# A change to a kernel

A Trainium2 kernel in Tile. Each change is traced through the code before it is run; then its result is given, and at the end why.

## The inputs

From the reference program:

~~~python
D_MODEL = 1024
BATCH = 1
SEQ = 1024
DEPTH = 2
DEC_BATCH = 8
DEC_SEQ = 8
PAST_LEN = 256
PAGE_SIZE = 128
N_A_LAYERS = DEPTH // 2
N_B_LAYERS = DEPTH - N_A_LAYERS
SSM_GROUP = 16
N_GROUPS = D_MODEL // SSM_GROUP
SSM_STATE = 64
SSM_CHUNK = 128
DT_MIN = 1e-3
DT_MAX = 1e-1
N_HEADS = 8
HEAD_DIM = 64
V_DIM = 2 * HEAD_DIM
QK_WIDTH = N_HEADS * 2 * HEAD_DIM
V_WIDTH = N_HEADS * V_DIM
D_FF = 2816
CONV_W = 3
Q_BLOCK = 128
NORM_EPS = 1e-6
kernel_name = 'yoco_s5_diffattn_convffn_step'
~~~

The reference program's inputs, by name, type and shape:

~~~text
x_prompt: float32 [1, 1024, 1024]
x_sample: float32 [8, 8, 1024]
state_ssm_re: float32 [1, 8, 64, 64]
state_ssm_im: float32 [1, 8, 64, 64]
state_conv: float32 [2, 8, 2, 5632]
cache_k: float32 [20, 128, 8, 128]
cache_v: float32 [20, 128, 8, 128]
page_table: int32 [8, 2]
a_pre_g: float32 [1, 1024]
a_post_g: float32 [1, 1024]
ssm_lam_re: float32 [1, 64, 64]
ssm_lam_im: float32 [1, 64, 64]
ssm_log_dt: float32 [1, 64]
ssm_b_re: float32 [1, 64, 64, 16]
ssm_b_im: float32 [1, 64, 64, 16]
ssm_c_re: float32 [1, 64, 16, 64]
ssm_c_im: float32 [1, 64, 16, 64]
ssm_d: float32 [1, 1024]
glu_w: float32 [1, 1024, 2048]
kv_norm_g: float32 [1024]
w_k: float32 [1024, 1024]
w_v: float32 [1024, 1024]
b_pre_g: float32 [1, 1024]
b_post_g: float32 [1, 1024]
w_q: float32 [1, 1024, 1024]
lam_q1: float32 [1, 64]
lam_k1: float32 [1, 64]
lam_q2: float32 [1, 64]
lam_k2: float32 [1, 64]
sub_g: float32 [1, 128]
w_o: float32 [1, 1024, 1024]
f_pre_g: float32 [2, 1024]
f_post_g: float32 [2, 1024]
w_up: float32 [2, 1024, 5632]
conv_w: float32 [2, 3, 5632]
conv_b: float32 [2, 5632]
w_down: float32 [2, 2816, 1024]
~~~

## The kernel

This version passes the check below. Parts that the changes do not touch are left out, as marked.

~~~python
import math
from contextlib import ExitStack
import concourse.bass as bass
import concourse.tile as tile
from concourse import mybir
from concourse.bass import ds, ts
from concourse.masks import make_identity
from concourse._compat import with_exitstack
F32 = mybir.dt.float32
BF16 = mybir.dt.bfloat16
F32R = mybir.dt.float32r
I32 = mybir.dt.int32
AF = mybir.ActivationFunctionType
ALU = mybir.AluOpType
AX = mybir.AxisListType
PSUM = bass.MemoryType.PSUM
DRAM = bass.MemoryType.DRAM
P = 128
D = 1024
KT = D // P
SEQ = 1024
NB = 8
NQ = 8
TS = NB * NQ
T = SEQ + TS
NTT = SEQ // P
G = 64
C = 16
S = 64
L = 8
NCH = SEQ // L
NU = NCH + NB
FF = 2816
F2 = 2 * FF
NF = FF // P
NH = 8
HD = 64
VD = 128
PAST = 256
EPS = 1e-6
LAM_INIT = 0.8 - 0.6 * math.exp(-0.3 * 1)
MAGIC = 12582912.0
RSQ_MAGIC = float(0x5F3759DF - (1 << 22) - (1 << 30))
TWO_PI = 6.283185
HALF_PI = 1.5707963
TG = SEQ + 10 * NB
def bc(ap, axis, n):
    a = ap.unsqueeze(axis)
    shp = list(a.shape)
    shp[axis] = n
    return a.broadcast_to(shp)
def consts():
    import numpy as np
    r = np.arange(P)
    h, j, q = r // 16, (r // 8) % 2, r % 8
    rows = np.stack([8.0 * 2.0 ** -(h + 1.0), q, j == 0, j == 1], axis=1).astype(np.float32)
    sel = ((h * NQ + q)[:, None] == np.arange(NH * NQ)[None, :]).astype(np.float32)
    return {"c_rows": rows, "c_sel": sel}
@with_exitstack
def trunk_kernel(ctx, tc, I, O):
    nc = tc.nc
    V = nc.vector
    A = nc.scalar
    PE = nc.tensor
    GP = nc.gpsimd
    uid = [0]
    def nm(s):
        uid[0] += 1
        return f"{s}_{uid[0]}"
    cpool = ctx.enter_context(tc.tile_pool(name="cpool", bufs=1))
    pspool = ctx.enter_context(tc.tile_pool(name="pspool", bufs=1, space=PSUM))
    dpool = ctx.enter_context(tc.tile_pool(name="dpool", bufs=1, space=DRAM))
    xpool = ctx.enter_context(tc.tile_pool(name="xpool", bufs=1, side="right"))
    def psum(tag="mm"):
        return pspool.tile([P, 512], F32, tag=tag, name=nm(tag), bufs=5 if tag == "mm" else 3)
    def psum_t():
        return psum("tr")
    def ctile(shape, tag, dtype=F32):
        return cpool.tile(shape, dtype, tag=tag, name=tag)
# ... lines 80 to 83 left out
    x1d = dpool.tile([T, D], F32, tag="x1d", name="x1d")
    zsd = dpool.tile([24, 96, P], F32, tag="zsd", name="zsd")
    def flat(t, n=512):
        return t[:, 0:n]
    def rstd_from(pool, ss, n, parts, tag, n_mean=D, bufs=None, pre=None, aside=False):
        kw = {"bufs": bufs} if bufs else {}
        v = pool.tile([P, n], F32, tag=tag + "v", name=nm("rv"), **kw)
        s = pool.tile([P, n], F32, tag=tag + "s", name=nm("rs"), **kw)
        r = pool.tile([P, n], F32, tag=tag + "r", name=nm("rr"), **kw)
# ... lines 93 to 110 left out
    xh = xpool.tile([P, KT, T], F32R, tag="xT_hi", name="xT_hi")
    xl = xpool.tile([P, KT, T], F32R, tag="xT_lo", name="xT_lo")
    def split_evac(hi_ap, lo_ap, ps_ap, scale=None):
        if scale is None:
            A.copy(hi_ap, ps_ap)
            V.tensor_tensor(lo_ap, ps_ap, hi_ap.bitcast(F32), ALU.subtract)
        else:
            A.mul(hi_ap, ps_ap, scale)
            V.scalar_tensor_tensor(lo_ap, ps_ap, scale, hi_ap.bitcast(F32), op0=ALU.mult, op1=ALU.subtract)
    def pexp(pool, out, x, shape, tag):
        def pt(shp, t, dtype=F32):
            return pool.tile(shp, dtype, tag=t, name=nm(t))
# ... lines 123 to 128 left out
        V.tensor_scalar(n, xc, 1.4426950408889634, MAGIC, op0=ALU.mult, op1=ALU.add)
        V.tensor_scalar(n, n, MAGIC, None, op0=ALU.subtract)
# ... lines 131 to 135 left out
        V.tensor_scalar(p2, n, 127.0, 8388608.0, op0=ALU.add, op1=ALU.mult)
        V.scalar_tensor_tensor(out, q, 1.0, p2.bitcast(F32), op0=ALU.add, op1=ALU.mult)
    def s5(then):
        with ExitStack() as c5:
            c5l = ExitStack()
            small = c5.enter_context(tc.tile_pool(name="s5small", bufs=1, side="right"))
            keep = c5l.enter_context(tc.tile_pool(name="s5keep", bufs=1))
            def kt_(shape, tag):
                return (keep if tag in ("Dt", "Yt") else small).tile(shape, F32, tag=tag, name=tag)
            xp = I["x_prompt"][0].rearrange("(k j) d -> k j d", j=L)
            xq = I["x_sample"]
            xsd = dpool.tile([TS, D], F32, tag="xsd", name="xsd")
            def smp(w):
                gw = P // NB * C
                return xsd[:, w * gw : (w + 1) * gw].rearrange("(b j) (g c) -> g b j c", j=L, c=C)
# ... lines 151 to 157 left out
            PH = kt_([P, 4, 8], "PH")
# ... lines 159 to 165 left out
            with tc.tile_pool(name="s5prep", bufs=1, reuse_waits="tile") as pr:
                def pt(shape, tag, dtype=F32):
                    return pr.tile(shape, dtype, tag=tag, name=tag)
# ... lines 169 to 183 left out
                xj = [pr.tile([P, D], F32, tag="xj", name=nm("xj"), bufs=4) for _ in range(4)]
# ... lines 185 to 195 left out
                for j in range(L):
                    if j >= 4:
                        xj.append(pr.tile([P, D], F32, tag="xj", name=nm("xj"), bufs=4))
# ... lines 199 to 250 left out
                R = pt([G, 10, S], "R")
# ... lines 252 to 288 left out
                NT = pt([G, 4, L, 2, S], "NT")
# ... lines 290 to 308 left out
                EX = pt([G, 4, 2, S], "EX")
# ... lines 310 to 366 left out
            bp = c5l.enter_context(tc.tile_pool(name="s5blk", bufs=2, reuse_waits="tile"))
            up = c5l.enter_context(tc.tile_pool(name="s5unit", bufs=2, reuse_waits="tile"))
            BG = 8
            NBK = G // BG
            NE = NCH + 1
# ... lines 372 to 374 left out
            def bt_(tag, bufs=None):
                return bp.tile([P, BG, P], F32, tag=tag, name=nm(tag), **({"bufs": bufs} if bufs else {}))
            M1s = [bt_(f"M1{i}", 1) for i in range(2)]
            Rs = [up.tile([P, 3, NE], F32, tag=f"R{i}", name=f"R{i}", bufs=1) for i in range(3)]
# ... lines 379 to 410 left out
            def load(b):
                zk = bp.tile([P, L, P], F32, tag="zk", name=nm("zk"), bufs=3)
                nc.sync.dma_start(zk, xp[:, :, b * P : (b + 1) * P])
                blocks[b] = [zk]
            def scale(b):
                xg = bt_("xg")
                zk = blocks[b][0]
                blocks[b].append(xg)
                for j in range(L):
                    A.mul(v4(xg)[:, :, j], zk[:, j].rearrange("p (g c) -> p g c", c=C), rs[:, j : j + 1])
                    if j % 4 == 3:
                        yield
            def tables(b):
                gs = slice(b * BG, (b + 1) * BG)
                def tb(w):
                    return Dt[:, w, :, gs].rearrange("p j g -> p g j").unsqueeze(3).broadcast_to([P, BG, L, C])
                def yb(w):
                    return Yt[:, w, gs].unsqueeze(2).broadcast_to([P, BG, L, C])
# ... lines 429 to 444 left out
            def lags(b):
# ... lines 446 to 455 left out
                dd = bp.tile([C, BG, C], F32, tag="dd", name=nm("dd"), bufs=1)
# ... lines 457 to 461 left out
            def ut(tag, w=P, bufs=2):
                return up.tile([P, 3, w], F32, tag=tag, name=nm(tag), bufs=bufs)
# ... lines 464 to 483 left out
            def states(k):
                b, u0, nu = units[k]
                U, M2, za = live[k]
                ps, pw = psum(), psum()
                for i in range(nu):
                    PE.matmul(ps[:, i * NU : (i + 1) * NU], M2[:, i, 0:P], U[:, i], start=True, stop=True)
                for i in range(nu):
                    PE.matmul(pw[:, i * P : (i + 1) * P], M2[:, i, 64 : 64 + P], U[:, i, NB:NU], start=True, stop=True)
                live[k] = U, za, ps, pw
            def factors(k):
                g0, nu = units[k][0] * BG + units[k][1], units[k][2]
                A.copy(Rs[k % 3][:, 0:nu, 1:NCH], bc(r8[:, g0 : g0 + nu], 2, NCH - 1))
            def scan(k):
                b, u0, nu = units[k]
                U, za, ps, pw = live[k]
                R = Rs[k % 3]
# ... lines 500 to 510 left out
                E = ut("E", NE)
# ... lines 512 to 517 left out
            def out(k):
                b, u0, nu = units[k]
                zk, xg, gn, cl, cw = blocks[b]
                M1 = M1s[b % 2]
                U, cE, sE = live.pop(k)
                g0 = b * BG + u0
                ps = psum()
# ... lines 525 to 537 left out
            def gelu(k):
                b, u0, nu = units[k]
                zk, ps = blocks[b][0], live.pop(k)
                A.activation(zk[:, :, u0 * C : (u0 + nu) * C].rearrange("p t (u c) -> p u t c", c=C),
                             ps[:, 0 : nu * P].rearrange("p (u t c) -> p u t c", t=L, c=C),
                             AF.Gelu_apprx_tanh)
                zs = up.tile([P, P], F32, tag="zs", name=nm("zs"))
                A.activation(zs[0 : 32 * nu], ps[0 : 32 * nu, 3 * P : 4 * P], AF.Gelu_apprx_tanh)
                nc.sync.dma_start(zsd[k, 0 : 32 * nu], zs[0 : 32 * nu])
            def z_out(b):
                zk = blocks.pop(b)[0]
                pz = [psum_t(), psum()]
                for jh in range(2):
# ... lines 551 to 563 left out
            with tc.manual_schedule():
                def run(*gs):
                    for g in gs:
                        next(g, None)
# ... lines 568 to 579 left out
                for k in range(-1, nun):
                    b, i = k // 3, k % 3
                    if k + 2 < nun:
                        turn(k + 2)
                    zo = z_out(b - 1) if i == b % 2 and b > 0 else iter(())
                    run(zo)
                    if k >= 0:
                        out(k)
                    if i == 1 and b + 1 < NBK:
                        lag = lags(b + 1)
                        run(lag)
# ... lines 591 to 597 left out
                    if k + 2 < nun:
                        factors(k + 2)
                    if i == b % 2 and b > 0 and b + 2 < NBK:
                        load(b + 2)
                    if i == 1 and b + 1 < NBK:
                        run(lag)
                        if b + 2 < NBK:
                            tab = tables(b + 2)
                            run(tab)
                            if b % 2 == 0:
                                ang = angles(b // 2 + 1)
                                run(ang)
                    if i == 2 and b + 2 < NBK:
                        sca = scale(b + 2)
                        run(sca, tab)
                        if b % 2 == 0:
                            run(ang)
                    if i == 0 and b + 1 < NBK:
                        run(sca, tab)
                for _ in z_out(NBK - 1):
# ... lines 618 to 625 left out
            wim = ps[0:G, S:P]
            q = slice(0, G)
            V.tensor_tensor(fs[:, 0], wre, lf[q, 0], ALU.mult)
            V.tensor_tensor(ft[:, 0], wim, lf[q, 1], ALU.mult)
# ... lines 630 to 651 left out
    wstack = ExitStack()
    pools = {}
    ORDER = [NTT] + list(range(NTT))
    ORDER_U = [0, 3, 1, 4, 2, 5, 6, NTT, 7]
    ORDER_O = [NTT, 0, 3, 1, 4, 2, 5, 6, 7]
    EARLY, LATE = ORDER_O[:5], ORDER_O[5:]
    def open_w():
        pools["w"] = wstack.enter_context(tc.tile_pool(name="wpool", bufs=1, reuse_waits="tile"))
    def open_dense():
        if "w" not in pools:
            open_w()
        pools["ph"] = wstack.enter_context(tc.tile_pool(name="phase", bufs=1, reuse_waits="tile"))
    def close_dense():
        wstack.close()
        pools.clear()
    NWX = 11
    def wslot(name, dtype=F32):
        c = pools["wc"] = (pools.get("wc", -1) + 1) % NWX
        return pools["w"].tile([P, 1024], dtype, tag=f"wx{c}", name=nm(name), bufs=1)
    def load_w(parts, gains=None):
        wp = pools["w"]
        raw = wp.tile([P, 1024], F32, tag="raw", name=nm("raw"), bufs=2)
        hi, lo = wslot("whi", F32R), wslot("wlo", F32R)
        for view, src in parts:
            nc.sync.dma_start(view(raw), src)
        if gains is not None:
            n = gains.shape[1]
            rv = raw.rearrange("p (n w) -> p n w", n=n)
            GP.tensor_tensor(rv, rv, bc(gains, 2, 1024 // n), ALU.mult)
        A.copy(hi, raw)
        V.tensor_tensor(lo, raw, hi.bitcast(F32), ALU.subtract)
        return hi, lo
    NACC, NGR = 14, 5
    def slot(tag, shape=None, dtype=F32):
        al = {"gx": "acc", "post": "acc", "junk": "gr"}
        shp, bufs = {"acc": ([P, 2 + SEQ + NB * 10], NACC), "gx": ([P, 4, 2 * P], NACC), "gr": ([P, 512], NGR),
                     "xr": ([P, D], 2), "junk": ([P, D], NGR), "post": ([P, D], NACC),
                     "cvo": ([P, 4, 18], 2), "cpar": ([P, 2 * NF, 20], 1), "ss": ([P, 1], 4)}[tag]
        tag = al.get(tag, tag)
        return pools["ph"].tile(shape or shp, dtype, tag=tag, name=nm(tag), bufs=bufs)
    def mm3(out, lh, ll, rh, rl, start, stop, skip=False):
        kw = {"skip_group_check": True} if skip else {}
        PE.matmul(out, lh, rh, start=start, stop=False, **kw)
        PE.matmul(out, lh, rl, start=False, stop=False, **kw)
        PE.matmul(out, ll, rh, start=False, stop=stop, **kw)
    def tokens(tt):
        return (tt * P, P) if tt < NTT else (SEQ, TS)
    def row_bcast(src):
        t = slot("post")
        nc.sync.dma_start(t, src.partition_broadcast(P))
        return t
    def square_sum(y, n):
        junk = slot("junk", dtype=BF16)
        ss = slot("ss")
        A.activation(junk[0:n, 0 : y.shape[1]], y, AF.Square, accum_out=ss[0:n])
        return ss[0:n]
    sums = {}
    def part(y, tt, post, cs):
        n = tokens(tt)[1]
        ss = square_sum(y, n)
        if tt in sums:
            p = sums[tt]
            V.scalar_tensor_tensor(p, ss, -0.5 / D, p, op0=ALU.mult, op1=ALU.add)
        else:
            p = sums[tt] = pools["ph"].tile([P, 1], F32, tag=f"pre{tt}", name=nm("pre"), bufs=1)[0:n]
            V.tensor_scalar(p, ss, -0.5 / D, -0.5 * EPS, op0=ALU.mult, op1=ALU.add)
        V.tensor_tensor(y, y, post[0:n, cs], ALU.mult)
    def tail_a(y, tt, post, xsrc, xdst, last=False, rest=slice(0, D), aside=False):
        t0, n = tokens(tt)
        xr = slot("xr")
        nc.sync.dma_start(xr[0:n], xsrc(tt))
        halves = (slice(512, D), slice(0, 512)) if last else (slice(0, D),)
        ss = square_sum(y[:, rest], n)
        for hs in halves if last else (rest,):
            V.tensor_tensor(y[:, hs], y[:, hs], post[0:n, hs], ALU.mult)
        r = rstd_from(pools["ph"], ss, 1, n, "n1", bufs=4, pre=sums.pop(tt, None), aside=aside)
        for hs in halves:
            V.scalar_tensor_tensor(y[:, hs], y[:, hs], r[0:n], xr[0:n, hs], op0=ALU.mult, op1=ALU.add)
            nc.sync.dma_start(xdst(tt)[:, hs], y[:, hs])
    def tail_n(y, tt, aside, gain=None):
        n = tokens(tt)[1]
        r = rstd_from(pools["ph"], square_sum(y, n), 1, n, "n1", bufs=4, aside=aside)
        if gain is None:
            A.mul(y, y, r[0:n])
        else:
            V.scalar_tensor_tensor(y, y, r[0:n], gain[0:n], op0=ALU.mult, op1=ALU.mult)
    def transposed(y, n):
        ps = psum_t()
        m = y.shape[1] // P
        for c in range(m):
            PE.transpose(ps[:, c * n : (c + 1) * n], y[:, c * P : (c + 1) * P], ident[0:n, 0:n])
        return ps[:, 0 : m * n].rearrange("p (c t) -> p c t", c=m)
    def tail_b(y, tt, scale=None):
        t0, n = tokens(tt)
        for h in range(2):
            split_evac(xh[:, 4 * h : 4 * h + 4, t0 : t0 + n], xl[:, 4 * h : 4 * h + 4, t0 : t0 + n],
                       transposed(y[:, 512 * h : 512 * h + 512], n), scale)
    HT = 384
    class Combos:
        def __init__(self):
            self.tiles = [slot("acc", [P, 3, HT], F32R) for _ in range(8)]
        def view(self, s, part, kt, n=1):
            t, a = divmod(4 * s + kt, 3)
            return self.tiles[4 * part + t][:, a : a + n]
        def rhs(self, s, kt):
            return [self.view(s, part, kt)[:, 0] for part in range(2)]
        def store(self, s, t, c0):
            k = 0
            while k < 4:
                n = min(3 - (4 * s + k) % 3, 4 - k)
                hi, lo = [self.view(s, part, k, n)[:, :, c0 : c0 + P] for part in range(2)]
                split_evac(hi, lo, t[:, k : k + n])
                k += n
        def pair(self, ya, yb, tt):
            t0 = tt * P
            tr = lambda y: transposed(y, P)
            t1, t2, t3, t4 = [slot("gr") for _ in range(4)]
            a, b = slice(0, 512), slice(512, D)
            V.tensor_tensor(t1, yb[:, a], ya[:, a], ALU.subtract)
            V.tensor_tensor(t3, yb[:, b], yb[:, a], ALU.subtract)
# ... lines 772 to 777 left out
    class Tail:
        def __init__(self):
            self.n, self.q, self.combos, self.gain, self.lag = [], [], None, None, 2
        def add(self, y, tt, *a, aside=False, **kw):
            tail_a(y, tt, *a, aside=aside, **kw)
            self.norm()
            self.n.append((y, tt, aside))
            if len(self.q) > self.lag:
                self.pop()
        def norm(self):
            for a in self.n:
                tail_n(*a, self.gain)
            self.q += [a[:2] for a in self.n]
            self.n = []
        def pop(self):
            if self.q:
                y, tt = self.q.pop(0)
                if self.combos and HT <= tt * P < 2 * HT:
                    self.combos.pair(self.first, y, tt)
                else:
                    tail_b(y, tt)
                    self.first = y
    tail = Tail()
    def x_in(tt):
        t0, n = tokens(tt)
        return I["x_prompt"][0, t0 : t0 + n] if tt < NTT else I["x_sample"].rearrange("b q d -> (b q) d")
    def x_out(tt):
        t0, n = tokens(tt)
        return O["y_prompt"][0, t0 : t0 + n] if tt < NTT else O["y_sample"].rearrange("b q d -> (b q) d")
    def x_scr(buf):
        def f(tt):
            t0, n = tokens(tt)
            return buf[t0 : t0 + n]
        return f
    def sample_pair(t=None):
        t = slot("gx", [P, KT, 2 * TS], F32R) if t is None else t
        A.copy(t[:, :, 0:TS], xh[:, :, SEQ:T].bitcast(F32))
        V.tensor_copy(t[:, :, TS : 2 * TS], xl[:, :, SEQ:T].bitcast(F32))
        return t
    def tok_mm(tt, units, xsx):
        t0, n = tokens(tt)
        ps = psum()
        for kt in range(KT):
            wh, wl = (u[:, kt % 2] for u in units[kt // 2])
            if n == P:
                mm3(ps, xh[:, kt, t0 : t0 + n], xl[:, kt, t0 : t0 + n], wh, wl, kt == 0, kt == KT - 1)
            else:
                PE.matmul(ps, xsx[:, kt], wh, start=kt == 0, stop=False)
                PE.matmul(ps, xsx[:, kt], wl, start=False, stop=kt == KT - 1)
        return ps
    def half_units(wsrc, half, gains=lambda k2: None):
        wv = wsrc.rearrange("(kt p) f -> p kt f", p=P)
        u3 = lambda t: t.rearrange("p (k f) -> p k f", f=512)
        hs = slice(half * 512, half * 512 + 512)
        units = []
        for k2 in range(KT // 2):
            hi, lo = load_w([(u3, wv[:, 2 * k2 : 2 * k2 + 2, hs])], gains(k2))
            units.append((u3(hi), u3(lo)))
        return units
    def fold_sample(dst, ps, t=None):
        t = slot("gr") if t is None else t
        A.copy(t[0:TS], ps[TS : 2 * TS])
        V.tensor_tensor(dst, ps[0:TS], t[0:TS], ALU.add)
    def glu_units(q):
        wv = I["glu_w"][0].rearrange("(kt p) f -> p kt f", p=P)
        u4 = lambda t: t.rearrange("p (k s f) -> p k s f", k=2, s=2)
        u3 = lambda t: t.rearrange("p (k f) -> p k f", k=2)
        us = []
        for k2 in range(KT // 2):
            hi, lo = load_w([(lambda r, s=s: u4(r)[:, :, s],
                              wv[:, 2 * k2 : 2 * k2 + 2, s * D + q * 256 : s * D + (q + 1) * 256])
                             for s in range(2)])
            us.append((u3(hi), u3(lo)))
        return us
    def glu(ws):
        zt = slot("acc")[0:TS, 0:D]
        zv = zt.rearrange("r (b g c) -> r b g c", g=8, c=16)
        for u in range(3):
            for j in range(min(3, 8 - 3 * u)):
                zs = zsd.rearrange("(b u) r w -> u r b w", u=3)[u, 32 * j : 32 * j + NB]
                nc.sync.dma_start(zv[:, :, 3 * u + j], zs.rearrange("s b (t c) -> (s t) b c", c=16))
        post = row_bcast(I["a_post_g"][0])
        tail.gain = row_bcast(I["f_pre_g"][0])
        ao = {}
        for q, tts, end in ((0, ORDER_U, ()), (1, ORDER_U, ()), (2, EARLY, ()), (3, ORDER_O, EARLY), (2, LATE, LATE)):
            if q or end:
                ws = glu_units(q)
            qs_ = slice(q * 256, (q + 1) * 256)
            for tt in tts:
                t0, n = tokens(tt)
                if tt in EARLY and q == 0 or tt in LATE and end is LATE:
                    ao[tt] = slot("acc")
                if end is LATE:
                    for cs in (slice(0, 512), slice(768, D)):
                        nc.sync.dma_start(ao[tt][:, cs], aod[t0 : t0 + n, cs])
                if q == 0 and tt == ORDER_U[4]:
                    tail_b(zt, NTT)
                    xsx = sample_pair()
                ps = tok_mm(tt, ws, None if n == P else xsx)
                if n < P:
                    g = slot("gr")[0:n]
                    fold_sample(g, ps)
                else:
                    g = ps
                sg = slot("gr")[0:n]
                A.activation(sg[:, 0:256], g[:, 256:512], AF.Sigmoid)
                yq = ao[tt][0:n, qs_] if tt in ao else sg[:, 256:512]
                V.tensor_tensor(yq, g[:, 0:256], sg[:, 0:256], ALU.mult)
                if tt in end:
                    if tt == 0:
                        tail.combos = Combos()
                    tail.add(ao[tt][0:n, 0:D], tt, post, x_in, x_scr(x1d), rest=qs_, aside=tt in EARLY)
                else:
                    part(yq, tt, post, qs_)
                    if tt in LATE:
                        nc.sync.dma_start(aod[t0 : t0 + n, qs_], yq)
                        tail.norm()
                        tail.pop()
            if q == 0:
                conv_params(0)
                lam_column(cpool)
        tail.norm()
    NPAR = 20
    NCV = 18
    LORD = (NTT, 0, 2, 4, 6)
    def conv_params(i):
        cpar = slot("cpar")
        pools["cpar"] = cpar
        for q in range(6):
            fq = min(8, 2 * NF - 8 * q)
            fs = slice(q * 8 * P, (q * 8 + fq) * P)
            rows = slot("xr")
            nc.sync.dma_start(rows[0:3, 0 : fq * P], I["conv_w"][i, :, fs])
            nc.sync.dma_start(rows[3:4, 0 : fq * P], I["conv_b"][i : i + 1, fs])
# ... lines 912 to 918 left out
    def ffn_up(i, down):
        cp = pools["cpar"]
        tail.gain = None
        wv = I["w_up"][i].rearrange("(kt p) f -> p kt f", p=P)
# ... lines 923 to 925 left out
        def inputs(f):
            raws, hbs = [], []
            for s in range(2):
                raw = pools["w"].tile([P, 1024], F32, tag="raw", name=nm("raw"), bufs=2)
                rv = u3(raw)
                nc.sync.dma_start(rv, wv[:, :, s * FF + f * P : s * FF + (f + 1) * P])
                raws.append(rv)
            a11, a12, a21, a22 = [r[:, 4 * k : 4 * k + 4] for r in raws for k in range(2)]
            s12, s34 = u3(slot("xr")), u3(slot("xr"))
            s1, s2, s3, s4 = [t[:, 4 * k : 4 * k + 4] for t in (s12, s34) for k in range(2)]
            V.tensor_tensor(s1, a21, a22, ALU.add)
# ... lines 937 to 944 left out
            for s in range(2):
                hb = slot("acc")
                hs = hb[:, 2 + SEQ :].rearrange("p (b r) -> p b r", r=10)
                GP.memset(hb[:, 0:2], 0.0)
                GP.tensor_copy(hs[:, :, 0:2], cp[:, s * NF + f, 4:NPAR].rearrange("p (b r) -> p b r", r=2))
                hbs.append(hb)
            st[f] = ws, hbs, []
        def prod(ps, w, k0, rhs, start):
            for k in range(4):
                rh, rl = rhs(k)
                mm3(ps[:, 0:HT], w[0][:, k0 + k], w[1][:, k0 + k], rh, rl, start and k == 0, k == 3, True)
        def x(k0, t0):
            return lambda k: (xh[:, k0 + k, t0 : t0 + HT], xl[:, k0 + k, t0 : t0 + HT])
        NAHEAD = 1
        def first(f):
            (wg, w12, w34, wv_), (hg, hv), _ = st[f]
            lo, hi = slice(2, 2 + HT), slice(2 + HT, 2 + 2 * HT)
            p1, p2, p3 = psum(), psum(), psum()
            v1, v2, v3 = [t[:, 0:HT] for t in (p1, p2, p3)]
# ... lines 964 to 984 left out
            yield
        def rest(f, s):
            ws, hbs, _ = st[f]
            hi, lo = ws[3 * s]
            hb = hbs[s]
            n0, wd = 2 * HT, T - 2 * HT
            hs = hb[:, 2 + SEQ :].rearrange("p (b r) -> p b r", r=10)
            ps = psum()
            for kt in range(KT):
                mm3(ps[:, 0:wd], hi[:, kt], lo[:, kt], xh[:, kt, n0:T], xl[:, kt, n0:T], kt == 0, kt == KT - 1)
            wp = SEQ - n0
            A.copy(hb[:, 2 + n0 : 2 + SEQ], ps[:, 0:wp])
            A.copy(hs[:, :, 2:10], ps[:, wp:wd].rearrange("p (b q) -> p b q", q=NQ))
        def conv(f, s):
            _, hbs, hcs = st[f]
            if s == 0 and f % 2 == 0:
                cvos[f] = slot("cvo")
            cvo = cvos[f - f % 2]
            ft = s * NF + f
            hb = hbs[s]
            hs = hb[:, 2 + SEQ :].rearrange("p (b r) -> p b r", r=10)
            hc = slot("acc")[:, 0:TG]
            A.activation(hc, hb[:, 2 : 2 + TG], AF.Identity, bias=cp[:, ft, 3:4], scale=cp[:, ft, 2:3])
            for tap in (1, 0):
# ... lines 1009 to 1011 left out
            GP.tensor_copy(co[:, 0:2], hb[:, SEQ : SEQ + 2])
            GP.tensor_copy(co[:, 2:NCV].rearrange("p (b r) -> p b r", r=2), hs[:, :, 8:10])
            if s == 0:
                A.activation(hc, hc, AF.Gelu_apprx_tanh)
            hcs.append(hc)
        def outputs(f):
            hcs = st.pop(f)[2]
            V.tensor_tensor(hcs[1], hcs[0], hcs[1], ALU.mult)
            nc.sync.dma_start(gd[f, :, 0:TG], hcs[1])
            if f % 2 == 1:
                cvo = cvos.pop(f - 1)
                ps = psum_t()
                for j in range(4):
                    PE.transpose(ps[0:NCV, j * P : (j + 1) * P], cvo[:, j], ident)
                cr = slot("gr")
                A.copy(cr[0:NCV], ps[0:NCV])
                crv = cr.rearrange("r (s f) -> r s f", s=2)
                fs = slice((f - 1) * P, (f + 1) * P)
                nc.sync.dma_start(O["conv_prompt"][i, 0].rearrange("r (s f) -> r s f", s=2)[:, :, fs], crv[0:2])
                nc.sync.dma_start(O["conv_sample"][i].rearrange("b r (s f) -> (b r) s f", s=2)[:, :, fs],
# ... lines 1032 to 1034 left out
        for _ in range(3):
            next(g)
            tail.pop()
        while tail.q:
            tail.pop()
        for s in range(2):
            rest(0, s)
            conv(0, s)
        outputs(0)
        for f in range(NAHEAD, NF):
# ... lines 1045 to 1047 left out
            for s, _ in enumerate(first(f)):
                rest(f, s)
                conv(f, s)
            outputs(f)
        tail.combos = None
    class Down:
        WOP = ("b11", "t1", "t2", "b21", "b22", "t3", "t4")
        AOP = {"b11": 0, "b21": 1, "t4": 2, "t1": 3, "t2": 4, "t3": 5, "b22": 6}
        def __init__(self, i):
            self.wv = I["w_down"][i].rearrange("(f p) d -> p f d", p=P)
            last = i == 0
            self.plan = [("p", 0, 2)] + [("s", f, 4) for f in (2, 6, 10, 14)] + [("p" if last else "s", 18, 4)]
            self.steps = []
            for c, (kind, f0, nf) in enumerate(self.plan):
                self.steps += [(c, tt) for tt in (ORDER if kind == "p" else LORD if c == len(self.plan) - 1 else (0, 2, 4, NTT, 6))]
            self.gx, self.ws, self.loads = {}, {}, {}
            fh, fl = [t.rearrange("p k t -> p (k t)") for t in (xh, xl)]
# ... lines 1065 to 1070 left out
        def weights(self, c):
# ... lines 1072 to 1079 left out
            for e in range(2):
                raw = [pools["w"].tile([P, 1024], F32, tag="raw", name=nm("raw"), bufs=2) for _ in range(2)]
                for k in range(2):
                    nc.sync.dma_start(raw[k], self.wv[:, f0 + 2 * e + k])
                t12, t34 = slot("xr"), slot("xr")
                v = {n: r[:, 512 * k : 512 * k + 512] for n, r, k in
                     (("b11", raw[0], 0), ("b12", raw[0], 1), ("b21", raw[1], 0), ("b22", raw[1], 1),
                      ("t1", t12, 0), ("t2", t12, 1), ("t3", t34, 0), ("t4", t34, 1))}
                dif = {"t1": ("b12", "b11"), "t2": ("b22", "t1"), "t3": ("b22", "b12"), "t4": ("b21", "t2")}
# ... lines 1089 to 1101 left out
        def load(self, c, n=99):
            if c < len(self.plan):
                if c not in self.loads:
                    self.loads[c] = self.weights(c)
                for _ in range(n):
                    if next(self.loads[c], 0) == 0:
                        break
        def piece(self):
            self.np = (self.np + 1) % 10
            return self.pc[self.np] if self.np < 7 else slot("acc", dtype=F32R)[:, 0:896]
        def upto(self, k):
            while self.staged <= min(k, len(self.steps) - 1):
                self.stage(self.staged)
                self.staged += 1
        def stage(self, k):
            c, tt = self.steps[k]
            kind, f0, nf = self.plan[c]
            t0, n = tokens(tt)
            if kind == "p" or tt == NTT:
                w = n if tt < NTT else 10 * NB
                if k == 1:
                    gr = self.gr0[:, 2 * P : 4 * P].rearrange("p (f t) -> p f t", f=2)
                else:
                    self.gr0 = gr = slot("xr" if k in (2, 3) else "gr")
                    gr = gr[:, 0 : nf * w].rearrange("p (f t) -> p f t", f=nf)
                if c:
                    gx = slot("gx", dtype=F32R)
                elif k < 2:
                    gx = slot("gr", [P, 2, 2 * P], F32R)
                else:
                    gx = self.first[(k + 1) % 3][:, 0 : 4 * P].rearrange("p (f t) -> p f t", f=2)
                if tt < NTT:
                    nc.sync.dma_start(gr, gd[f0 : f0 + nf, :, t0 : t0 + n].rearrange("f p t -> p f t"))
                    split_evac(gx[:, 0:nf, 0:n], gx[:, 0:nf, n : 2 * n], gr)
                else:
                    e = TG - 2 - SEQ
                    nc.sync.dma_start(gr[:, :, 0:e], gd[f0 : f0 + nf, :, SEQ + 2 : TG].rearrange("f p t -> p f t"))
                    q4 = lambda a, r: a.rearrange("p f (b q) -> p f b q", q=r)
                    split_evac(q4(gx[:, 0:nf, 0:n], NQ), q4(gx[:, 0:nf, n : 2 * n], NQ),
                               q4(gr, 10)[:, :, :, 0:NQ])
                self.gx[k] = gx
                return
            self.gx[k] = []
            for e in range(2):
                gr = slot("gr", [P, 2, 2 * P])
                nc.sync.dma_start(gr, gd[f0 + 2 * e : f0 + 2 * e + 2, :, t0 : t0 + 2 * P].rearrange("f p t -> p f t"))
                hi, lo = [self.piece().rearrange("p (o t) -> p o t", t=P) for _ in range(2)]
                sr = slot("gr").rearrange("p (o t) -> p o t", t=P)
                a11, a21, a12, a22 = [gr[:, f, P * h : P * h + P] for f in range(2) for h in range(2)]
                s1, s2, s3, s4 = [sr[:, o] for o in range(4)]
                GP.tensor_tensor(s1, a21, a22, ALU.add)
                GP.tensor_tensor(s2, s1, a11, ALU.subtract)
                GP.tensor_tensor(s3, a11, a21, ALU.subtract)
                GP.tensor_tensor(s4, a12, s2, ALU.subtract)
                split_evac(hi[:, 0:2], lo[:, 0:2], gr[:, :, 0:P])
                split_evac(hi[:, 2], lo[:, 2], a22)
                split_evac(hi[:, 3:7], lo[:, 3:7], sr)
                self.gx[k].append((hi, lo))
        def begin(self):
            self.load(0)
            self.upto(1)
    def ffn_down(dn, i, xsrc, xdst, norm):
        acc = {}
        post = [None]
        nch = len(dn.plan)
        def done(tt):
            n = tokens(tt)[1]
            y = acc[tt][0:n, 0:D]
            if n < P:
                u = slot("xr")
                A.copy(u[0:n], acc[tt][n : 2 * n, 0:D])
                V.tensor_tensor(y, y, u[0:n], ALU.add)
            if norm:
                tail.add(y, tt, post[0], xsrc, xdst)
            else:
                tail_a(y, tt, post[0], xsrc, xdst, tt == NTT - 1)
        def plain(k, c, tt):
            kind, f0, nf = dn.plan[c]
            n = tokens(tt)[1]
            if c == 0:
                acc[tt] = slot("acc")
            gx, ws = dn.gx.pop(k), dn.ws[c]
            pa = [psum(), psum()]
            for f in range(nf):
                wh, wl = ws[f]
                st, sp = f == 0, f == nf - 1
                if n == P:
                    seq = ((gx[:, f, 0:P], wh), (gx[:, f, 0:P], wl), (gx[:, f, P : 2 * P], wh))
                else:
                    seq = ((gx[:, f, 0 : 2 * n], wh), (gx[:, f, 0 : 2 * n], wl))
                for j, (lt, wt) in enumerate(seq):
                    for h in range(2):
                        PE.matmul(pa[h], lt, wt[:, h * 512 : (h + 1) * 512],
                                  start=st and j == 0, stop=sp and j == len(seq) - 1)
            for h in range(2):
                a = acc[tt][:, h * 512 : (h + 1) * 512]
                if c == 0:
                    A.copy(a, pa[h])
                else:
                    V.tensor_tensor(a, pa[h], a, ALU.add)
        def add(tt, h, ps):
            a = acc[tt][:, h * 512 : (h + 1) * 512]
            V.tensor_tensor(a, ps, a, ALU.add)
        def sample(k, c):
            gx, ws = dn.gx.pop(k), dn.ws[c]
            def prod(ps, o, w, start):
                for e in range(2):
                    for j in range(2):
                        PE.matmul(ps, gx[:, 2 * e + o, 0 : 2 * TS], ws[e, w][j], start=start and e + j == 0,
                                  stop=e + j == 2, skip_group_check=True)
            p1, p2 = psum(), psum()
            prod(p1, 0, "b11", True)
            add(NTT, 1, p1)
            prod(p2, 0, "t1", True)
            prod(p2, 1, "b22", False)
            add(NTT, 1, p2)
            prod(p1, 1, "b21", False)
            add(NTT, 0, p1)
        def pair(k, c, ta):
            gx, ws = dn.gx.pop(k), dn.ws[c]
            def prod(ps, w, start):
                for e in range(2):
                    (ah, al), (wh, wl) = gx[e], ws[e, w]
                    o = dn.AOP[w]
                    mm3(ps, ah[:, o], al[:, o], wh, wl, start and e == 0, e == 1, True)
            p1, p2 = psum(), psum()
            prod(p1, "b11", True)
            add(ta, 0, p1)
            yield
            prod(p2, "t1", True)
            add(ta + 1, 1, p2)
            yield
            yield
            prod(p1, "t2", False)
            add(ta, 1, p1)
            yield
            p3 = psum()
            prod(p3, "b21", True)
            add(ta, 0, p3)
            yield
            prod(p2, "b22", False)
            add(ta, 1, p2)
            yield
            prod(p1, "t3", False)
            add(ta + 1, 1, p1)
            yield
            prod(p1, "t4", False)
            add(ta + 1, 0, p1)
            yield
        rest, ends = [], []
        def flush():
            while rest:
                g, cn = rest.pop()
                next(g)
                dn.load(cn, 1)
        def finish():
            while ends:
                done(ends.pop(0))
        for k, (c, tt) in enumerate(dn.steps):
            kind, f0, nf = dn.plan[c]
            if c == nch - 1 and post[0] is None:
                post[0] = row_bcast(I["f_post_g"][i])
            if kind == "p":
                dn.upto(k + 2)
                plain(k, c, tt)
                flush()
                if c == 0:
                    dn.load(1, 2)
            elif tt == NTT:
                sample(k, c)
                flush()
                dn.upto(k + 1)
                finish()
            else:
                last = tt == 6
                g = pair(k, c, tt)
                for j in range(7):
                    if j == 2:
                        flush()
                        dn.upto(k + 1)
                        if not (norm is False and last):
                            finish()
                    next(g)
                    if last and j != 2:
                        dn.load(c + 1, 1)
                if not last:
                    dn.load(c + 1, 1 if norm and c == nch - 2 else (3, 2, 2)[tt // 2])
                rest.append((g, c + 1 if last else nch))
            if c == nch - 1:
                ends += [tt] if kind == "p" or tt == NTT else [tt, tt + 1]
                if kind == "p":
                    finish()
        flush()
        finish()
        tail.norm()
    def lam_column(lp):
        for t, src in ((kvgc, I["kv_norm_g"]), (bpgc, I["b_pre_g"][0])):
            g = slot("gr")
            nc.sync.dma_start(g[:, 0:KT], src.rearrange("(kt p) -> p kt", p=P))
            A.copy(t, g[:, 0:KT])
        pr_ = lp.tile([P, 2], F32, tag="lpr", name="lpr")
        for k in range(2):
            t = slot("gr")
            a, b = t[:, 0:HD], t[:, HD : 2 * HD]
            nc.sync.dma_start(a, I[f"lam_q{k + 1}"][0].partition_broadcast(P))
# ... lines 1307 to 1309 left out
        e = lp.tile([P, 2], F32, tag="le", name="le")
        pexp(lp, e, pr_, [P, 2], "lx")
        V.tensor_tensor(nlam, e[:, 1:2], e[:, 0:1], ALU.subtract)
        V.tensor_scalar(nlam, nlam, -LAM_INIT, None, op0=ALU.add)
        g = slot("gr")
        nc.sync.dma_start(g[:, 0:1], I["sub_g"][0].rearrange("(e o) -> e o", o=1))
        V.tensor_scalar(sgc, g[:, 0:1], 1.0 - LAM_INIT, None, op0=ALU.mult)
    NK = PAST + NQ
    class Samples:
        def __init__(self, pool):
            self.pool = pool
            t = self.t = lambda shape, tag, bufs=1: pool.tile(shape, F32, tag=tag, name=nm(tag), bufs=bufs)
            cst = t([P, 4], "cst")
            GP.dma_start(cst, I["c_rows"])
            cut = lambda w, *ns: [w[:, sum(ns[:i]) : sum(ns[: i + 1])] for i in range(len(ns))]
            bs, s0, s1, self.sel, self.sq, c0 = cut(slot("acc"), NK, NK, NK, NH * NQ, VD, TS)
            c1, *obs = cut(slot("acc"), TS, *[2 * VD] * 4)
            self.sts, self.cbs = (s0, s1), (c0, c1)
            self.obs = [o.rearrange("p (g e) -> p g e", e=VD) for o in obs]
# ... lines 1329 to 1337 left out
            self.pgt = pool.tile([1, NB * 2], I32, tag="pgt", name="pgt", bufs=1)
            GP.dma_start(self.pgt, I["page_table"].rearrange("b n -> (b n)").rearrange("(o x) -> o x", o=1))
            self.kT, self.st, self.w = {}, {}, {}
        def queries(self, qtok):
# ... lines 1342 to 1349 left out
            for j in range(2):
                s = slice(64 * j, 64 * j + 64)
                for hp in range(2):
                    c0 = hp * 16 + j * 8
                    for g in range(2):
                        A.copy(self.qb[g][s, :, hp::2, c0 : c0 + 8], pv[s, 4 * g : 4 * g + 4, hp::2])
        def new_keys(self):
            ks = slot("acc")[0:TS, 0:D]
            nc.sync.dma_start(ks, kd[SEQ:T])
            self.ksT = slot("cpar", [P, NH, TS])
            ps = psum_t()
            for h in range(NH):
                PE.transpose(ps[:, h * TS : (h + 1) * TS], ks[:, h * P : (h + 1) * P], ident[0:TS, 0:TS])
            V.tensor_copy(self.ksT, ps.rearrange("p (h t) -> p h t", t=TS))
        def page(self, cache, b, n):
            t = slot("acc")
            pg = nc.sync.value_load(self.pgt[0:1, 2 * b + n : 2 * b + n + 1], min_val=0,
                                    max_val=I["cache_k"].shape[0] - 1)
            nc.sync.dma_start(t[:, 0:D], I[cache][ds(pg, 1)].rearrange("o p h e -> (o p) (h e)"))
            return t
        def keys(self, b):
            kp = [self.page("cache_k", b, n) for n in range(2)]
            kT = [slot("acc", [P, 4, NK]) for _ in range(2)]
            for n in range(2):
                for hh in range(2):
# ... lines 1375 to 1383 left out
        def scores(self, b):
            kT = self.kT.pop(b)
            ps = psum()
            for hp in range(2):
# ... lines 1388 to 1400 left out
        def weights(self, b):
            st, cb = self.st.pop(b)
            ps = psum_t()
            for n in range(3):
                w = min(P, NK - n * P)
                PE.matmul(ps[0:w, n * TS : (n + 1) * TS], st[:, n * P : n * P + w], cb, start=True, stop=True)
            if b % 4 == 0:
                self.wt = slot("xr", [P, 4, 3, TS])
            wt = self.wt[:, b % 4]
            A.copy(wt[:, 0:2], ps[:, 0 : 2 * TS].rearrange("p (n t) -> p n t", t=TS))
            A.copy(wt[0:NQ, 2], ps[0:NQ, 2 * TS : 3 * TS])
            self.w[b] = wt
        def values(self, b):
            wt = self.w.pop(b)
            vp = [self.page("cache_v", b, n) for n in range(2)] + [slot("acc")]
            nc.sync.dma_start(vp[2][0:NQ, 0:D], vd[SEQ + b * NQ : SEQ + (b + 1) * NQ])
            ps = psum()
# ... lines 1418 to 1436 left out
    def kv_proj(sa):
# ... lines 1438 to 1445 left out
        u3 = lambda t: t.rearrange("p (k f) -> p k f", f=512)
        qtok = [slot("acc")[0:TS, 0:512] for _ in range(2)]
        def q_steps():
            for half in range(2):
                ps = psum()
                for k2 in range(KT // 2):
                    raw = pools["w"].tile([P, 1024], F32, tag="raw", name=nm("raw"), bufs=2)
                    hi, lo = slot("xr", dtype=F32R), slot("xr", dtype=F32R)
                    nc.sync.dma_start(u3(raw), wq[:, 2 * k2 : 2 * k2 + 2, half * 512 : half * 512 + 512])
                    split_evac(hi, lo, raw)
                    yield
                    for i in range(2):
# ... lines 1458 to 1463 left out
        for wname, oname, scr in (("w_k", "k", kd), ("w_v", "v", vd)):
            op = O[oname + "_prompt"][0].rearrange("t h e -> t (h e)")
            os_ = O[oname + "_sample"].rearrange("b q h e -> (b q) (h e)")
            for half in range(2):
                ws = half_units(I[wname], half, kvg)
                hs = slice(half * 512, half * 512 + 512)
                for tt in ORDER:
                    t0, n = tokens(tt)
                    ps = tok_mm(tt, ws, xsx)
                    o = slot("gr")
                    if n == P:
                        A.copy(o, ps)
                    else:
                        fold_sample(o[0:n], ps)
                    nc.sync.dma_start(scr[t0 : t0 + n, hs], o[0:n])
                    nc.sync.dma_start(op[t0 : t0 + n, hs] if tt < NTT else os_[:, hs], o[0:n])
                    tail.pop()
# ... lines 1481 to 1500 left out
    def attention():
        with ExitStack() as ca:
            ap1 = ca.enter_context(tc.tile_pool(name="att1", bufs=1, reuse_waits="tile"))
            ap = ca.enter_context(tc.tile_pool(name="att", bufs=1, reuse_waits="tile"))
            def at(shape, tag, bufs=1, dtype=F32, pool=None):
                return (pool or ap).tile(shape, dtype, tag=tag, name=nm(tag), bufs=bufs)
            wq = I["w_q"][0].rearrange("(kt p) f -> p kt f", p=P)
            heads = {}
            QY = (1, 3, 5)
            def bias(h):
                tb = at([P, SEQ], "tb", 2, pool=ap1)
                if h == 0:
                    GP.iota(tb, pattern=[[4, SEQ]], base=-4 * (SEQ - P), channel_multiplier=-4,
                            allow_small_or_imprecise_dtypes=True)
                    GP.affine_select(tb[:, SEQ - P :], tb[:, SEQ - P :], pattern=[[-1, P]], compare_op=ALU.is_ge,
                                     fill=-1e32, base=0, channel_multiplier=1)
                else:
                    GP.tensor_scalar(tb, heads[h - 1]["tb"], 0.5, None, op0=ALU.mult)
                return tb
            def values_in(h):
                v = heads[h]["v"] = at([P, NTT, VD], f"v{h % 2}")
                (nc.sync if h else GP).dma_start(v, vd[0:SEQ, h * P : (h + 1) * P].rearrange("(n p) e -> p n e", p=P))
            def prep(h):
                hc = slice(h * P, (h + 1) * P)
                H = heads[h] = {}
# ... lines 1526 to 1569 left out
            def row_in(tt):
                t0, n = tokens(tt)
                e = D if tt == NTT else D - 2 * P
                rows[tt] = at([P, D], ("kr", "row")[tt % 2])
                nc.sync.dma_start(rows[tt][0:n, 0:e], od[t0 : t0 + n, 0:e])
            def row_T(tt):
                t = rows.pop(tt)
                if tt < NTT:
                    for h in (NH - 2, NH - 1):
                        A.copy(t[:, h * P : (h + 1) * P], heads[h]["oh"][:, tt])
                tail_b(t[0 : tokens(tt)[1]], tt, sgc)
            us = []
            def o_weights(k2):
                wv = I["w_o"][0].rearrange("(kt p) f -> p kt f", p=P)
                tags = (("qwh", "qwl"), ("kh00", "kh10"), ("kl00", "kl10"), ("qx00", "qx10"))[k2]
                raw = at([P, 2, 512], "qraw")
                hi, lo = [at([P, 2, 512], t, 1, F32R) for t in tags]
                nc.sync.dma_start(raw, wv[:, 2 * k2 : 2 * k2 + 2, 0:512])
                A.copy(hi, raw)
                (GP if k2 < OWG else V).tensor_tensor(lo, raw, hi.bitcast(F32), ALU.subtract)
                us.append((hi, lo))
            def o_half(tt, us, xsx):
                t0, n = tokens(tt)
                ps = tok_mm(tt, us, xsx)
                o = at([P, 512], "oo", 2)
                if n == P:
                    A.copy(o, ps)
                else:
                    fold_sample(o[0:n], ps, at([P, 512], "oo", 2))
                (GP if tt in OL else nc.scalar).dma_start(yod[t0 : t0 + n], o[0:n])
            def stage_a(h, i):
                H = heads[h]
# ... lines 1602 to 1604 left out
                S_ = [at([P, SEQ], f"S{j}", 4) for j in range(2)]
# ... lines 1606 to 1621 left out
            def stage_b(h, i, S_, sl, mid=None):
                H = heads[h]
# ... lines 1624 to 1657 left out
            LA = 3
            OL = (0,)
            OWG = 4
            OWN = (-3, -2, -1, 0)
            STEPS = [0, 1, 1, 2, 2, 3, 3, 4, 4, 4]
            steps = {}
            QORD = [0, 1, 2, 3, 4, 5, 6, 7]
# ... lines 1665 to 1695 left out
                    def mid():
                        if i == NTT - 2:
                            o_half(NTT, us, sample_pair(at([P, KT, 2 * TS], "v0", 1, F32R)))
                        elif i + 2 in EARLY:
                            o_half(i + 2, us, None)
# ... lines 1701 to 1709 left out
        post = row_bcast(I["b_post_g"][0])
# ... lines 1711 to 1744 left out
    dtile = lambda name, shape: dpool.tile(shape, F32, tag=name, name=name)
# ... lines 1746 to 1758 left out
    def glu_first():
        open_w()
        first["ws"] = glu_units(0)
# ... lines 1762 to 1767 left out
    with tc.tile_pool(name="satt", bufs=1, reuse_waits="tile") as sp:
# ... lines 1769 to 1777 left out
_INS = ["x_prompt", "x_sample", "state_ssm_re", "state_ssm_im", "state_conv", "cache_k", "cache_v", "page_table",
# ... lines 1779 to 1781 left out
_OUTS = [("y_prompt", (1, SEQ, D)), ("y_sample", (NB, NQ, D)), ("ssm_re_prompt", (1, 1, G, S)),
# ... lines 1783 to 1785 left out
def kernel(**inputs):
# ... lines 1787 to 1790 left out
    arrays, I, O = {}, {}, {}
    for name, a in [(n, inputs[n]) for n in _INS] + list(consts().items()):
        a = np.ascontiguousarray(a)
        arrays[f"in_{name}_dram"] = a
        I[name] = nc.dram_tensor(f"in_{name}_dram", a.shape, mybir.dt.from_np(a.dtype), kind="ExternalInput").ap()
    for name, shape in _OUTS:
        O[name] = nc.dram_tensor(f"out_{name}_dram", shape, F32, kind="ExternalOutput").ap()
# ... lines 1798 to 1802 left out
~~~

## The check

Each version is built for the chip and then run in the instruction-level simulator with its race detector on. The run must end, and the outputs must be finite and agree with the reference within bounds. A version can fail by a data race, a semaphore race, a deadlock, NaN or inf, wrong values, a read of memory that it has not written, or a refusal by the build. The simulator fills memory that was never written with NaN and refuses most reads of bytes that still belong to an earlier tile. Tile gives a tile its slot at its first write; tiles of one tag take their slots in the order in which the code first writes them, while other ready work may be reordered; a deadlock over slots is found when the kernel is built.

## Change 1, to the kernel above

~~~diff
--- before.py
+++ after.py
@@ -716,10 +716,11 @@
             p = sums[tt] = pools["ph"].tile([P, 1], F32, tag=f"pre{tt}", name=nm("pre"), bufs=1)[0:n]
             V.tensor_scalar(p, ss, -0.5 / D, -0.5 * EPS, op0=ALU.mult, op1=ALU.add)
         V.tensor_tensor(y, y, post[0:n, cs], ALU.mult)
-    def tail_a(y, tt, post, xsrc, xdst, last=False, rest=slice(0, D), aside=False):
+    def tail_a(y, tt, post, xsrc, xdst, last=False, rest=slice(0, D), aside=False, xr=None):
         t0, n = tokens(tt)
-        xr = slot("xr")
-        nc.sync.dma_start(xr[0:n], xsrc(tt))
+        if xr is None:
+            xr = slot("xr")
+            nc.sync.dma_start(xr[0:n], xsrc(tt))
         halves = (slice(512, D), slice(0, 512)) if last else (slice(0, D),)
         ss = square_sum(y[:, rest], n)
         for hs in halves if last else (rest,):
@@ -1161,20 +1162,29 @@
             self.load(0)
             self.upto(1)
     def ffn_down(dn, i, xsrc, xdst, norm):
-        acc = {}
+        acc, res = {}, {}
         post = [None]
         nch = len(dn.plan)
+        def fetch(j):
+            if not norm and j <= NTT:
+                tt = ORDER[j]
+                r = slot("xr") if j % 2 else pools["w"].tile([P, 1024], F32, tag="raw", name=nm("raw"), bufs=2)
+                nc.sync.dma_start(r[0 : tokens(tt)[1]], xsrc(tt))
+                res[tt] = r
         def done(tt):
             n = tokens(tt)[1]
             y = acc[tt][0:n, 0:D]
             if n < P:
-                u = slot("xr")
-                A.copy(u[0:n], acc[tt][n : 2 * n, 0:D])
-                V.tensor_tensor(y, y, u[0:n], ALU.add)
+                for h in range(2):
+                    hs = slice(512 * h, 512 * h + 512)
+                    u = slot("gr")
+                    A.copy(u[0:n], acc[tt][n : 2 * n, hs])
+                    V.tensor_tensor(y[:, hs], y[:, hs], u[0:n], ALU.add)
             if norm:
                 tail.add(y, tt, post[0], xsrc, xdst)
             else:
-                tail_a(y, tt, post[0], xsrc, xdst, tt == NTT - 1)
+                tail_a(y, tt, post[0], xsrc, xdst, tt == NTT - 1, xr=res.pop(tt))
+                fetch(ORDER.index(tt) + 4)
         def plain(k, c, tt):
             kind, f0, nf = dn.plan[c]
             n = tokens(tt)[1]
@@ -1261,6 +1271,8 @@
             kind, f0, nf = dn.plan[c]
             if c == nch - 1 and post[0] is None:
                 post[0] = row_bcast(I["f_post_g"][i])
+                for j in range(4):
+                    fetch(j)
             if kind == "p":
                 dn.upto(k + 2)
                 plain(k, c, tt)
~~~

### Trace

1. The diff by hunk.
 - `tail_a` gains `xr=None`. With a tile given, the `slot("xr")` and its load are skipped.
 - `ffn_down` gains `res` and `fetch(j)`. For `norm` false it loads `xsrc(ORDER[j])` into tag "xr" for odd j and tag "raw" of `pools["w"]` for even j, both with bufs 2.
 - `done` folds the sample rows through two "gr" tiles of 512 columns instead of one "xr" tile. It passes `res.pop(tt)` and then calls `fetch(ORDER.index(tt) + 4)`.
 - At the first step of the last chunk, after `row_bcast`, `fetch(0..3)` is called.

2. The keys of `res`. ORDER is [8,0,1,2,3,4,5,6,7]. The initial fetches cover tt 8, 0, 1, 2.
 - If `done` runs in this order, each pop finds its key. `finish` pops `ends` from the front. For i = 1 the last chunk is kind "s" with LORD (8,0,2,4,6), so `ends` receives 8, then 0,1, then 2,3, 4,5 and 6,7.
 - First trip: done(8) pops index 0 and fetches index 4 (tt 3). Then done(0) fetches index 5 (tt 4), and done(3), index 4, fetches index 8 (tt 7).
 - done(4) to done(7) ask for indices 9 to 12, which `j <= NTT` refuses. Last trip: done(7) pops tt 7, fetched by done(3). Every pop has its key. With kind "p" the order would be ORDER itself, so the result does not hang on the unseen call.

3. Slots in steady state. Index 4 needs a "raw" slot; indices 0 and 2 hold the two. `fetch(4)` follows `tail_a` for index 0 in the code, whose last read of that tile is the `scalar_tensor_tensor` with `xr[0:n, hs]`. Index 5 in the same way follows index 1 on "xr". No fetch requires the release of a tile that is consumed after it in this stretch.

4. Do other users of "xr" or "raw" appear while both slots are held?
 - `stage` uses "xr" only for k in (2, 3), which are steps of chunk 0.
 - `done` formerly used "xr" for u; it now uses "gr". Had it stayed, done(8) would have needed a slot held for tt 0 and tt 2.
 - `dn.load(c + 1)` in the last chunk asks for chunk 6, and `c < len(self.plan)` is false.
 - One user remains: `flush` carries `cn = c + 1` from the last pair of chunk 4, so a piece of chunk 5's weights is produced after the fetches are written in the code.

5. That late piece. The loads of chunk 5 during chunk 4, for `norm` false, are 3 + 2 + 2 after tt 0, 2, 4 and 6 during tt 6 (j other than 2). That is 13, and the flush at step (5, NTT) makes 14.
 - WOP has 7 operands and there are two e values, so 14 pieces match one operand per yield. The yields sit in left-out lines; the count agrees with the printed schedule.
 - The fourteenth is then "t4" of e = 1, computed as b21 minus t2 into `t34`. It reads `raw[1]` and `t12`.
 - Is any tile of "xr" or "raw" first written in it? `t34` is first written by "t3", the sixth in WOP, which is piece 13, before the fetches. The raw tiles are loaded at the head of e. So the late piece takes no new slot of either tag.

6. Does waiting on that piece close a cycle? `fetch(1)` and `fetch(3)` need t12 and t34 released, and `fetch(2)` needs `raw[1]`; all three wait for piece 14.
 - Piece 14 needs b21, t2 and a destination for its hi and lo that is free. Those depend on chunk 4's readers, the last of which is `next(g)` in the same `flush`, just before the load.
 - That matmul and `sample` on the TensorEngine read weights and `gx` staged a step earlier. None reads `res`.
 - The fetches sit on the sync queue, and the piece's arithmetic is on compute engines with no DMA behind the fetches to wait for. The next DMAs behind them are the stage loads of step (5, 0), which piece 14 does not need. No cycle arises, even if each engine keeps code order.
 - The first reader of `res` is done(8), called at j == 2 of the pair at tt 0, after the flush.

7. The "gr" tiles in `done`. The tag has 5 slots of [P, 512] F32, 2048 bytes.
 - Just before done(8), `dn.upto(k + 1)` writes four "gr" tiles; their last readers are the `split_evac` calls into pieces or an "acc" slot.
 - Does a piece wait on something that follows u? The ring has 10 pieces, 4 per stage, so stage k+1 reuses two of stage k-1, whose pair has been flushed. It does not wait on `done`.
 - `square_sum` takes junk from the same tag straight after u, so this position in the order already had to be free. Each u is read once and dies.
 - On the `norm` true path, `plain` is followed by the same `done`. A stage two ahead holds only a few "gr" tiles, and u now comes before junk on the same tag.

8. Shapes and operands of the fold. `A.copy(u[0:64], acc[tt][64:128, hs])` moves from partition 64 to 0 on ScalarE, with 512 columns on both sides. The add takes `y[:, hs]` and `u[0:64]`, both starting at partition 0, hence the same quadrant and outside the hang condition the Trainium skill gives for two SBUF inputs of VectorE. The halves cover columns 0..1023. The values equal the former sum.

9. The fetched tile. "raw" is [P, 1024] F32 and D is 1024. The DMA fills `r[0:n]` with n = 64 or 128, and `tail_a` reads `xr[0:n, hs]` over the same rows. Nothing unwritten is read. For tt 7, `halves` splits only the columns.

10. The moved DRAM read. The Trainium skill's DMA page states that two DMAs on one queue are not ordered and that the completion semaphore must be waited on. The source is read earlier than before, but only after the whole up projection, whose input came from the same rows in x. Tile records the dependency between writer and reader of a tile; the call naming `xsrc` is left out. `xdst` writes for one tt touch rows of that tt, issued after its residual was consumed.

11. Space: no new tag, no larger shape, no larger bufs.

12. Weighing. No fault was found. The riskiest access is the load into both "xr" slots and both "raw" slots while the last weight piece of chunk 5 is still to come. It closes because WOP places "t3" before "t4", so `t34` already has its slot, and that piece depends on nothing behind the fetches. The remaining doubt is the hidden yield layout. The forecast is a pass.

Verdict before the run: it passes the check (chance of passing: 87 in 100).

### Result

The version passed the check. It also gave the right result on a Trainium2 chip.

## Why change 1 passed

A near version deadlocked:

~~~text
DeadlockException: Deadlock detected!
Tile raw_4242_25214 (needed by I-25215, InstDMACopy from kernel.py::1172) is waiting for a slot of tag 'raw' of pool 'wpool' (bufs=2); all of that tag's slots are held by raw_4217_25084, raw_4219_25088.
Tile xr_4236_25194 (needed by I-25195, InstTensorCopy from kernel.py::1179) is waiting for a slot of tag 'xr' of pool 'phase' (bufs=2); all of that tag's slots are held by xr_4218_25086, xr_4220_25090.
If the tiles on a line above must be live at the same time, raise bufs= for their tag or give some of them another tag.
  line 1808, in kernel: with tile.TileContext(nc, schedule_with_timeline_sim=True) as tc:
~~~

From that version to this one:

~~~diff
--- before.py
+++ after.py
@@ -1176,7 +1176,9 @@
             y = acc[tt][0:n, 0:D]
             if n < P:
-                u = slot("xr")
-                A.copy(u[0:n], acc[tt][n : 2 * n, 0:D])
-                V.tensor_tensor(y, y, u[0:n], ALU.add)
+                for h in range(2):
+                    hs = slice(512 * h, 512 * h + 512)
+                    u = slot("gr")
+                    A.copy(u[0:n], acc[tt][n : 2 * n, hs])
+                    V.tensor_tensor(y[:, hs], y[:, hs], u[0:n], ALU.add)
             if norm:
                 tail.add(y, tt, post[0], xsrc, xdst)
~~~

The risk is slots. For `norm` false the four early `fetch` calls fill both bufs of two tags: "raw" with the residuals of tt 8 and tt 1, "xr" with those of tt 0 and tt 2. The "xr" tiles are released only by `tail_a` for tt 0 and tt 2, which come after `done(NTT)`. So the fold of the sample rows inside `done(NTT)` may not ask for "xr". Here it asks for `slot("gr")`, whose tiles are short-lived, and each half lasts one copy and one add.

The near version kept `u = slot("xr")`. Its message shows an `InstTensorCopy` waiting for "xr", held by xr_4218 and xr_4220. Its line 1179 is the copy into `u`, by the diff's line numbers, and the holders are the residuals of tt 0 and tt 2. The DMA for raw_4242 waits on raw_4217 and raw_4219. That DMA, at line 1172, is the one in `fetch`, here `fetch(4)`, and raw_4217 is the residual of tt 8, which is read only after the stuck fold.

The deciding rule, from the message and the code: a tile needs a free slot of its tag, and the slots of that tag must not all be held by tiles that are released only by work behind the waiter. Before the change "xr" was taken inside `tail_a`, after `u`, so nothing was held early. The late weight piece also fits: "t3" precedes "t4" in `WOP`, so by the printed schedule of 14 pieces it takes no new slot.

The trace in hindsight. The forecast was right. Step 4 decided it: "Had it stayed, done(8) would have needed a slot held for tt 0 and tt 2", which is the near version's "xr" line.

Step 7 is false for the trip it examines: "stage k+1 reuses two of stage k-1". At the pair of tt 0 in the last chunk, step k-1 is the sample step, which takes a "gx" tile and no piece; the two reused pieces belong to the pair of tt 6 in chunk 4. That pair is flushed too, so the conclusion stands.

The 14 pieces recount as 3 + 2 + 2 + 6 + 1. Steps 5 and 6 rested on left-out yields in `weights`, and step 10 on the left-out call naming `xsrc`. The pass settles both for the checker, and the chip gave the right result.

To carry over. When loads are moved ahead so that they hold every slot of a tag, list each other request for that tag between the early load and its last reader, including scratch tiles inside the function that does the reading.
